# A change to a kernel

A Trainium2 kernel in raw Bass. Each change is traced through the code before it is run; then its result is given, and at the end why.

## The inputs

From the reference program:

~~~python
D_MODEL = 1024
BATCH = 1
SEQ = 512
DEPTH = 2
N_MIXERS = 2
N_RET_LAYERS = (DEPTH + N_MIXERS - 1) // N_MIXERS
N_S5_LAYERS = DEPTH // N_MIXERS
N_MOD = 9
D_FF = 2816
RET_HEADS = 4
RET_QK_DIM = D_MODEL // RET_HEADS
RET_V_DIM = 2 * D_MODEL // RET_HEADS
RET_CHUNK = 128
ROPE_THETA = 10000.0
S5_GROUP = 16
S5_GROUPS = D_MODEL // S5_GROUP
S5_STATE = 64
DT_MIN = 0.001
DT_MAX = 0.1
NORM_EPS = 1e-6
GN_EPS = 1e-5
kernel_name = "hybrid_retention_s5_macaron_adaln"
_drawn_inputs = setup_inputs
def setup_inputs(seed: int = 0) -> dict:
    key = jax.random.key(seed)
    ks = jax.random.split(key, 20)
    D, f32 = D_MODEL, jnp.float32
    G, P, K = S5_GROUPS, S5_STATE, S5_GROUP
    nrm = lambda k, shape, s: jax.random.normal(k, shape, f32) * s
    x = nrm(ks[0], (BATCH, SEQ, D), 1.0)
    c = nrm(ks[1], (BATCH, D), 1.0)
    positions = jnp.broadcast_to(jnp.arange(SEQ, dtype=jnp.int32), (BATCH, SEQ))
    ada_w = nrm(ks[2], (DEPTH, D, N_MOD * D), 0.5 * D ** -0.5)
    ada_b = nrm(ks[3], (DEPTH, N_MOD * D), 0.01)
    norm_g = 1.0 + nrm(ks[4], (DEPTH, 3, D), 0.02)
    ffn_w_in = nrm(ks[5], (DEPTH, 2, D, 2 * D_FF), D ** -0.5)
    ffn_w_out = nrm(ks[6], (DEPTH, 2, D_FF, D), D_FF ** -0.5)
    ret_in_w = 2 * RET_HEADS * RET_QK_DIM + 2 * RET_HEADS * RET_V_DIM
    ret_w_in = nrm(ks[7], (N_RET_LAYERS, D, ret_in_w), D ** -0.5)
    ret_w_out = nrm(ks[8], (N_RET_LAYERS, RET_HEADS * RET_V_DIM, D), (RET_HEADS * RET_V_DIM) ** -0.5)
    s5_a_re = -0.5 + nrm(ks[9], (N_S5_LAYERS, G, P), 0.01)
    s5_a_im = jnp.broadcast_to(math.pi * jnp.arange(P, dtype=f32), (N_S5_LAYERS, G, P))
    s5_b_re = nrm(ks[10], (N_S5_LAYERS, G, P, K), (2 * K) ** -0.5)
    s5_b_im = nrm(ks[11], (N_S5_LAYERS, G, P, K), (2 * K) ** -0.5)
    s5_c_re = nrm(ks[12], (N_S5_LAYERS, G, K, P), (2 * P) ** -0.5)
    s5_c_im = nrm(ks[13], (N_S5_LAYERS, G, K, P), (2 * P) ** -0.5)
    s5_d = nrm(ks[14], (N_S5_LAYERS, D), 1.0)
    s5_log_dt = jax.random.uniform(ks[15], (N_S5_LAYERS, G), f32,
                                   math.log(DT_MIN), math.log(DT_MAX))
    s5_w_glu = nrm(ks[16], (N_S5_LAYERS, D, 2 * D), D ** -0.5)
    final_g = 1.0 + nrm(ks[17], (D,), 0.02)
    return {"x": x, "c": c, "positions": positions,
            "ada_w": ada_w, "ada_b": ada_b, "norm_g": norm_g,
            "ffn_w_in": ffn_w_in, "ffn_w_out": ffn_w_out,
            "ret_w_in": ret_w_in, "ret_w_out": ret_w_out,
            "s5_a_re": s5_a_re, "s5_a_im": s5_a_im,
            "s5_b_re": s5_b_re, "s5_b_im": s5_b_im,
            "s5_c_re": s5_c_re, "s5_c_im": s5_c_im,
            "s5_d": s5_d, "s5_log_dt": s5_log_dt, "s5_w_glu": s5_w_glu,
            "final_g": final_g}
def setup_inputs(seed=0):
    import zlib
    import numpy as np
    out = dict(_drawn_inputs(seed))
    spreads = {}
    factors = {'ada_b': 4.287,
     'norm_g': 5.491,
     's5_a_re': 64.0,
     's5_a_im': 63.312,
     's5_b_re': 64.0,
     's5_b_im': 64.0,
     's5_c_re': 64.0,
     's5_c_im': 64.0,
     's5_log_dt': 64.0,
     'final_g': 8.185}
    for name, (base, spread) in spreads.items():
        noise = np.random.default_rng([zlib.crc32(name.encode()), seed]).standard_normal(out[name].shape)
        drawn = base * np.exp(spread * noise) if base else spread * noise
        out[name] = __import__('jax').numpy.asarray(drawn.astype(out[name].dtype))
    for name, factor in factors.items():
        out[name] = (out[name] * factor).astype(out[name].dtype)
    return out
~~~

## The kernel

This version passes the check below. Parts that the changes do not touch are left out, as marked.

~~~python
from contextlib import ExitStack, contextmanager
import numpy as np
import concourse.bass as bass
from concourse import mybir
F32 = mybir.dt.float32
F32R = mybir.dt.float32r
I32 = mybir.dt.int32
ALU = mybir.AluOpType
ACT = mybir.ActivationFunctionType
P = 128
D = 1024
L = 512
KT = D // P
TT = L // P
# ... lines 15 to 18 left out
DV = 2 * D // HEADS
CW = 256
# ... lines 21 to 29 left out
C_GLU = 134
# ... lines 31 to 33 left out
EARLY, LATE = slice(0, L // 2), slice(L // 2, L)
# ... lines 35 to 38 left out
G, NS, SK = 64, 64, 16
SC = P // SK
NC = L // SC
GB = P // SK
REC = 4 * D
R_WIN, R_YS, R_CT, R_ST, R_MT = 0, D, 2 * D, 2 * D + D // 2, 3 * D
# ... lines 45 to 54 left out
class Steps:
# ... lines 56 to 59 left out
    def __call__(self, ins):
        ins.then_inc(self.sem, 1)
# ... lines 62 to 66 left out
    def loop(self, count, per, lo=0):
# ... lines 68 to 74 left out
def build(nc, ins, out):
    pos_d = ins["positions"]
    ctx = ExitStack()
    with ctx:
# ... lines 79 to 82 left out
        place = {"end": arena_at}
        def sb(name, shape, dt=F32, at=None):
            size = 4 * int(np.prod(shape[1:]))
            if at is None:
                at = place["end"]
                place["end"] = (at + size + 31) // 32 * 32
                assert place["end"] <= nc.sbuf_usable_end, (name, place["end"])
            return nc.alloc_sbuf_tensor_at(name, shape, dt, offset=at)
        HB = 4 * KT * L
        h_at = place["end"]
        h_hi = sb("h_hi", [P, KT, L], F32R)
        h_lo = sb("h_lo", [P, KT, L], F32R)
        w_raw = [sb(f"w_raw{s}", [P, 8, CW]) for s in range(2)]
        w_hi = [sb(f"w_hi{s}", [P, 8, CW], F32R) for s in range(2)]
        w_lo = [sb(f"w_lo{s}", [P, 8, CW], F32R) for s in range(2)]
# ... lines 98 to 103 stand in the diff
        ones_d = sb("ones_d", [P, 1])
        mods = sb("mods", [P, 2 * N_MOD * KT])
        par = sb("par", [P, N_PAR])
        scale1 = sb("scale1", [P, KT])
# ... lines 108 to 117 left out
        g_at = place["end"]
# ... lines 119 to 125 left out
        pz_at = place["end"]
        pw1, pw2 = sb("pw1", [P, G, SC + 1]), sb("pw2", [P, G, SC + 1])
        pwx1, pwx2 = sb("pwx1", [P, G, SC]), sb("pwx2", [P, G, SC])
# ... lines 129 to 131 left out
        tz_at = place["end"]
        b_raw, bb_tmp = sb("b_raw", [P, 2, GB, SK]), sb("bb_tmp", [P, 2, GB, SK])
        bb = sb("bb", [P, 2, GB, SK])
        c_raw = sb("c_raw", [P, 2, GB, SK])
        assert place["end"] <= pz_at + HB
        place["end"] = pz_at + HB
        tabs = [sb(f"tabs{j}", [P, 2, G // 2, NC], F32, (g_at, gl_at)[j] + TAB_TILE * 4 * L) for j in range(2)]
        tab_tmp = sb("tab_tmp", [P, G // 2, NC // 2], F32, g_at + (TAB_TILE - 2) * 4 * L)
        us = sb("us", [P, KT, GB * NC], F32, pz_at)
        gelu_hi, gelu_lo = sb("gelu_hi", [P, KT, L], F32R, g_at + 4 * HB), sb("gelu_lo", [P, KT, L], F32R, pz_at)
        win_out = sb("win_out", [P, D], F32, g_at + 18 * 4 * L)
        lag_raw, lag_out = (sb(n, [P, P], F32, g_at + 20 * 4 * L + 4 * P * k) for k, n in enumerate(("lag_raw", "lag_out")))
        xs = sb("xs", [P, GB, SC, SK], F32, gl_at + 18 * 4 * L)
        xt = sb("xt", [P, GB, SC, SK], F32, gl_at + 20 * 4 * L)
        d_diag = sb("d_diag", [P, KT, P], F32, sq_at)
# ... lines 147 to 154 stand in the diff
        place["end"] = right + 4 * L * 5
        x_sb = sb("x_sb", [P, KT, L])
        ys = sb("ys", [P, GB, SC + 1, SK], F32, right)
        yt = sb("yt", [P, GB, SC + 1, SK], F32, right + 4 * GB * (SC + 1) * SK)
        hop_at = right + 8 * GB * (SC + 1) * SK
        spread, spread_in = sb("spread", [P, NC], F32, hop_at), sb("spread_in", [P, NC], F32, hop_at + 4 * NC)
        us_shift = sb("us_shift", [P, GB, KT], F32, hop_at + 8 * NC)
        s5_masks = sb("s5_masks", [P, SK + GB], F32, hop_at + 12 * NC)
# ... lines 163 to 170 stand in the diff
        o_n = sq[:, 0, :]
        RT = HEADS * DV // P
        v_hi, v_lo = g_hi[:, RT:RT + TT, :], g_lo[:, RT:RT + TT, :]
        q_hi, q_lo = g_hi[:, RT + TT:RT + TT + 2, :], g_lo[:, RT + TT:RT + TT + 2, :]
        slots = [s_buf[:, 0], s_buf[:, 1], sq[:, 0], sq[:, 1]]
        gy = [s_buf[:, 0], s_buf[:, 1]]
        y_in = [sq[:, 0], sq[:, 1]]
        x_spill = nc.dram_tensor("x_spill", [P, KT, L], F32, kind="Internal").ap()
        rec = nc.dram_tensor("s5_rec", [KT, P, R_MT], F32, kind="Internal").ap()
        lag_rec = nc.dram_tensor("s5_lags", [KT, P, D], F32, kind="Internal").ap()
        u_dram = nc.dram_tensor("u_dram", [KT, SC, P, NC], F32, kind="Internal").ap()
        y_dram = nc.dram_tensor("y_dram", [KT, SC, P, NC], F32, kind="Internal").ap()
        ps = ctx.enter_context(nc.psum_tensor("ps", [P, 8, L], F32))
        w_landed = [sem(f"w_landed{s}") for s in range(2)]
        w_hi_done, w_lo_done, w_used = sem("w_hi_done"), sem("w_lo_done"), sem("w_used")
# ... lines 186 to 210 left out
        score_done, masked, s_hi_done, s_lo_done = sem("score_done"), sem("masked"), sem("s_hi_done"), sem("s_lo_done")
# ... lines 212 to 224 left out
        u_out = [sem(f"u_out{r}") for r in range(2)]
        y_out, yt_in = [sem(f"y_out{r}") for r in range(2)], [sem(f"yt_in{r}") for r in range(2)]
# ... lines 227 to 229 left out
        consts_e, zeroed, decays_done = sem("consts_e"), sem("zeroed"), sem("decays_done")
        v_done, v_read, sc_done, y_done, gelu_done = sem("v_done"), sem("v_read"), sem("sc_done"), sem("y_done"), sem("gelu_done")
        a5_hi, a5_lo, gate_done = sem("a5_hi"), sem("a5_lo"), sem("gate_done")
        def raw_f32(ap):
            return ap.bitcast(F32)
        def rows(w):
# ... lines 236 to 242 left out
        def _(sp):
# ... lines 244 to 246 left out
            def load_ada(Q, l, q, h):
                for p in (2 * h, 2 * h + 1):
                    sp.wait_ge(ada_used, Q * 4 + (p + 1))
                    src = ins["ada_w"][l, bass.ds(q * 4 + p, 1)].rearrange("a p n -> (a p) n")
                    sp.dma_start(ada_raw[:, p % 2], src).then_inc(ada_landed[p % 2], 16)
            def ffn(f):
# ... lines 253 to 263 left out
                if f == 2:
                    for i in range(ADA_IN):
                        in_pair(i, i * 2 + n0, False)
                        if i == 0:
                            sp.wait_ge(h_lo_done, (HK[NORM_OF[f]] + 1) * KT)
                            sp.dma_start(d_diag[:], ins["s5_diag"]).then_inc(masks_in, 16)
                            sp.dma_start(s5_masks[:], ins["s5_masks"]).then_inc(masks_in, 16)
                        if i < KT:
                            if i:
                                sp.wait_ge(b_used, i)
                            sp.dma_start(b_raw[:], ins["s5_b"][i]).then_inc(b_in, 16)
                        if 0 < i <= KT:
                            if i > 1:
                                sp.wait_ge(c_used, i - 1)
                            sp.dma_start(c_raw[:], ins["s5_c"][i - 1]).then_inc(c_in, 16)
# ... lines 279 to 289 left out
                if f == 2:
                    sp.wait_ge(lag_done, KT)
                    sp.wait_ge(ys_stored, 16 * KT)
                    sp.dma_start(csil[:], ins["c"].broadcast_to([P, D])).then_inc(c_row_in, 16)
                with sp.Fori(0, 2) as j:
                    n, k = j * 6 + (n0 + 2 * FFN_PAIRS), 0
                    for dp in range(2):
                        for c, r in enumerate(FFN_OUT):
                            load(n + k, k, ffn_out[f][:, 8 * c:8 * c + r, bass.ds(j * 2 * CW + dp * CW, CW)])
                            k += 1
                            if a_out is not None and c:
                                Q = j * 2 + (a_out + dp)
                                load_ada(Q, *q_of(Q), c - 1)
            def retention():
                def head_chunk(h, k):
                    at = (h * CW, h * CW + D, h * DV + 2 * D, h * DV + (2 * D + CW),
# ... lines 306 to 311 left out
                def head(h):
                    head_chunk(h, 2)
                    head_chunk(h, 3)
                    sp.wait_ge(masked, h * TT + 1)
                    sp.dma_start(decay[:], ins["decay"][bass.ds(h, 1), :, :].rearrange("a p n -> (a p) n")
                                 ).then_inc(decay_in, 16)
                    sp.dma_start(lag_rec[bass.ds(h * 2, 2)], ins["s5_zero"]).then_inc(rec_zeroed, 16)
# ... lines 319 to 336 left out
            def s5():
                def glu_pair(dp):
                    for k in range(2):
                        load(dp * 2 + (C_GLU + k), k, glu_w[:, :, bass.ds(dp * CW + (D, 0)[k], CW)])
                def table(b):
                    sp.dma_start(tables[b][:, 0:R_MT], rec[b]).then_inc(tb_in[b], 16)
                    sp.dma_start(tables[b][:, R_MT:REC], lag_rec[b]).then_inc(tb_in[b], 16)
                glu_pair(0)
                sp.wait_ge(w_used, C_GLU + 1)
                sp.wait_ge(tabs_out, 64)
                sp.wait_ge(win_stored, 16 * KT)
                sp.wait_ge(lag_stored, 16 * KT * SC)
                sp.wait_ge(ys_stored, 16 * KT)
                for b in range(2, 6):
                    table(b)
                for b in range(KT):
                    sp.wait_ge(gelu_done, b + 1)
                    sp.dma_start(y_dram[b].rearrange("i (k g) c -> (i k) (g c)", g=GB), gy[b % 2]).then_inc(y_out[b % 2], 16)
                    sp.wait_ge(y_out[b % 2], 16 * (b // 2 + 1))
                    if b >= 2:
                        sp.wait_ge(a5_lo, b - 1)
                    sp.dma_start(y_in[b % 2].rearrange("p (i c) -> p i c", i=SC),
                                 y_dram[b].rearrange("i p c -> p i c")).then_inc(yt_in[b % 2], 16)
                    if b + 4 in (6, 7):
                        sp.wait_ge(y_done, b + 1)
                        table(b + 4)
                    if b == 4:
                        glu_pair(1)
                glu_pair(2)
                glu_pair(3)
            sp.dma_start(par[:], ins["par"]).then_inc(par_in, 16)
            for pr in range(2):
                sp.dma_start(x_sb[:, 2 * pr:2 * pr + 2], ins["x_t"][:, 2 * pr:2 * pr + 2]).then_inc(x_in[pr], 16)
            sp.dma_start(csil[:], ins["c"].broadcast_to([P, D])).then_inc(c_row_in, 16)
            sp.dma_start(ada_first[:, 0], ins["ada_first"][0]).then_inc(tile_in[0], 16)
            for h in range(2):
                r = slice(h * HALF, (h + 1) * HALF)
                sp.dma_start(w_raw[0][:, r], ffn_in[0][:, r, 0:CW]).then_inc(w_first[0][h], 16)
            for t in range(2, KT):
                sp.dma_start(ada_first[:, t], ins["ada_first"][t]).then_inc(tile_in[t], 16)
            sp.dma_start(sm[:, 0:2], ins["s5_a"]).then_inc(params_in, 16)
            sp.dma_start(s5_const[:], ins["s5_const"]).then_inc(params_in, 16)
            sp.dma_start(dt[:], ins["s5_log_dt"].broadcast_to([P, G])).then_inc(dt_in, 16)
            sp.dma_start(freq[:], ins["inv_freq"]).then_inc(rot_in, 16)
            sp.dma_start(pos[:], pos_d.broadcast_to([P, L])).then_inc(rot_in, 16)
# ... lines 382 to 394 left out
        def _(pool):
# ... lines 396 to 398 left out
            nc.gpsimd.memset(ones_d[:], 1.0 / D).then_inc(consts, 1)
# ... lines 400 to 412 left out
            def retention():
                with pool.Fori(0, HEADS) as h:
                    for I in range(TT):
                        pool.wait_ge(gn_var, h * TT + (I + 1))
                        nc.gpsimd.tensor_tensor(gn[:, I % 2, 1:2], gn[:, I % 2, 0:1], mhalf[:, 0:1],
                                                ALU.pow).then_inc(gn_rstd, 1)
            def s5():
# ... lines 420 to 427 stand in the diff
                    if b == US_DVE:
                        pool.wait_ge(v_done, 1)
                    elif b < 5:
# ... lines 431 to 433 left out
                    v = us[:, b].rearrange("p (g c) -> p g c", c=NC)
                    pool.wait_ge(tile_in[b], 32)
                    nc.gpsimd.tensor_tensor(v, v, spread[:].unsqueeze(1).broadcast_to([P, GB, NC]),
                                            ALU.mult).then_inc(us_scaled, 1)
# ... lines 438 to 453 left out
        def _(act):
            st = Steps(act, act_steps)
            copy = lambda o, i: nc.scalar.activation(o, i, ACT.Copy)
            def split_hi(n, k, r=8):
                act.wait_ge(w_landed[k % 2], landed(n, k))
                act.wait_ge(w_used, n)
                copy(w_hi[k % 2][:, 0:HALF, :], w_raw[k % 2][:, 0:HALF, :]).then_inc(w_hi_half, 1)
                split_hi_rest(k, r)
            def split_hi_rest(k, r=8):
                copy(w_hi[k % 2][:, HALF:r, :], w_raw[k % 2][:, HALF:r, :]).then_inc(w_hi_done, 1)
            def split_hi_half(n, k):
                act.wait_ge(w_landed[k % 2], landed(n, k))
                act.wait_ge(w_used, n)
                copy(w_hi[k % 2][:, 0:HALF, :], w_raw[k % 2][:, 0:HALF, :]).then_inc(w_hi_half, 1)
            def two_step_norm(k, shift, n, pair, late_gate=None):
                e = EARLY_AT[k]
                def square_of(t, cols, ready, count, done):
                    act.wait_ge(ready, count)
# ... lines 472 to 520 left out
            def u_tile(t):
                if t >= 2:
                    act.wait_ge(u_out[t % 2], 16 * (t // 2))
# ... lines 524 to 527 left out
                act.dma_start(u_dram[t].rearrange("j p c -> p j c"),
                              s_buf[:, t % 2].rearrange("p (j c) -> p j c", j=SC)).then_inc(u_out[t % 2], 16)
            def us_load(t):
                if t == CSIL_TILE:
                    act.wait_ge(mods_done, MODS_NEED[5])
                act.wait_ge(u_out[t % 2], 16 * (t // 2 + 1))
                act.dma_start(us[:, t], u_dram[t].rearrange("j (k g) c -> (j k) (g c)", g=GB)).then_inc(tile_in[t], 16)
# ... lines 535 to 594 left out
            def ffn(f, last=False):
                n0 = C_FFN[f]
                def in_pair(i, b=None, begun=False, stored=False, lagged=None):
# ... lines 598 to 609 left out
                    copy(g_hi[:, bass.ds(i * 2, 2), :], s_buf[:]).then_inc(g_hi_done, 1)
# ... lines 611 to 614 left out
                if f == 2:
# ... lines 616 to 619 left out
                    act.wait_ge(lag_stored, 16 * KT * SC)
# ... lines 621 to 652 left out
            def win_copy(b):
# ... lines 654 to 656 left out
                copy(win_out[:], ps[:, 4:6].rearrange("p a n -> p (a n)")).then_inc(win_copied, 1)
                act.wait_ge(win_copied, b + 1)
                act.dma_start(rec[b, :, R_WIN:R_WIN + D], win_out[:]).then_inc(win_stored, 16)
            def lag_copy(b):
                act.wait_ge(ys_done, b + 1)
                act.dma_start(rec[b, :, R_YS:R_YS + D].rearrange("p (g n) -> p g n", g=GB),
                              ys[:, :, 1:SC + 1, :].rearrange("p g d k -> p g (d k)")).then_inc(ys_stored, 16)
# ... lines 664 to 666 left out
                copy(lag_raw[:].rearrange("p (k g) -> p k g", g=GB),
                     ps[:, 6, 0:P].rearrange("p (g k) -> p k g", g=GB)).then_inc(lag_copied, 1)
            def lag_store(b):
# ... lines 670 to 672 left out
                for j in range(SC):
                    to = lag_rec[b, j * SK:(j + 1) * SK].rearrange("k (g n) -> (k g) n", n=P)
                    act.dma_start(to[:, j * SK:P], lag_out[:, 0:P - j * SK]).then_inc(lag_stored, 16)
            def sines():
# ... lines 677 to 679 left out
                nc.scalar.activation(cos[:], s_buf[:, 0], ACT.Sin).then_inc(trig_done, 1)
            def retention():
                with act.Fori(0, HEADS) as h:
                    n = h * 6 + C_RET
                    split_hi(n + 2, 2)
                    for k in range(2):
                        act.wait_ge(rot_done, h * 2 + (k + 1))
                        copy((q_hi, k_hi)[k][:, 0:2, :], s_buf[:]).then_inc(rot_hi_done, 1)
# ... lines 688 to 702 left out
                    act.wait_ge(s_lo_done, h * TT + TT)
# ... lines 704 to 708 left out
                    for pr in range(2):
                        act.wait_ge(gated, h * 2 + (pr + 1))
                        copy(g_hi[:, bass.ds(h * TT + 2 * pr, 2), :], o_t[:, 2 * pr:2 * pr + 2, :]).then_inc(a_hi_done, 1)
                    split_hi(n + 7, 7)
            def v_part(h, n, e):
                act.wait_ge(w_used, n + (e + 4))
                copy(v_hi[:, :, e * CW:(e + 1) * CW],
                     ps[:, 4 + 2 * e:6 + 2 * e].rearrange("p b (t n) -> p (b t) n", t=2)).then_inc(v_hi_done, 1)
# ... lines 717 to 747 stand in the diff
                    if dp == 0:
                        split_hi(n + 2, 0)
                    if dp == OUT_PAIRS - 1:
                        gates = lambda banks, cols: A(s_buf[:, :, cols], ps[:, banks, cols], ACT.Sigmoid).then_inc(gate_done, 1)
# ... lines 752 to 758 left out
                    A(s_buf[:], ps[:, GLU_GATE[dp % 2]], ACT.Sigmoid).then_inc(gate_done, 1)
# ... lines 760 to 763 left out
            act.sem_inc(w_hi_done, 1)
# ... lines 765 to 770 left out
            for pr in range(2, OUT_PAIRS):
                act.dma_start(x_sb[:, 2 * pr:2 * pr + 2], ins["x_t"][:, 2 * pr:2 * pr + 2]).then_inc(x_in[pr], 16)
            for h in range(2):
                r = slice(h * HALF, (h + 1) * HALF)
                act.dma_start(w_raw[1][:, r], ffn_in[0][:, r, FF:FF + CW]).then_inc(w_first[1][h], 16)
                if h == 0:
                    act.dma_start(ada_first[:, 1], ins["ada_first"][1]).then_inc(tile_in[1], 16)
# ... lines 778 to 783 left out
            for h in range(2):
                r = slice(h * HALF, (h + 1) * HALF)
                for k in range(2):
                    act.wait_ge(w_first[k][h], 16)
                    copy(w_hi[k][:, r], w_raw[k][:, r]).then_inc((w_hi_half, w_hi_done)[h], 1)
# ... lines 789 to 803 left out
        def _(dve):
            st = Steps(dve, dve_steps)
            V = nc.vector
            def split_lo(n, k, r=8):
                split_lo_half(n, k)
                split_lo_rest(n, k, r)
            def split_lo_half(n, k):
                dve.wait_ge(w_hi_half, n + 2)
                V.tensor_tensor(w_lo[k % 2][:, 0:HALF, :], w_raw[k % 2][:, 0:HALF, :],
                                raw_f32(w_hi[k % 2][:, 0:HALF, :]), ALU.subtract).then_inc(w_lo_half, 1)
            def split_lo_rest(n, k, r=8):
                dve.wait_ge(w_hi_done, n + 2)
                V.tensor_tensor(w_lo[k % 2][:, HALF:r, :], w_raw[k % 2][:, HALF:r, :],
                                raw_f32(w_hi[k % 2][:, HALF:r, :]), ALU.subtract).then_inc(w_lo_done, 1)
# ... lines 818 to 820 left out
            def ada_half(Q, h):
                for p in (2 * h, 2 * h + 1):
                    dve.wait_ge(ada_landed[p % 2], Q * 32 + (16 + 16 * (p // 2)))
                    modulation(ada_raw[:, p % 2], slice(Q * 4 + 4 * ADA_FIRST + p, Q * 4 + 4 * ADA_FIRST + p + 1)).then_inc(ada_used, 1)
                if h:
                    dve.wait_ge(ada_used, Q * 4 + 6)
# ... lines 827 to 840 left out
            def two_step_norm(k, l, s, n, pair, gated=None):
# ... lines 842 to 875 left out
                for t in range(2):
                    dve.wait_ge(early_tile, 2 * e + t + 1)
                    last_residual(t, GLU_BANKS[1][1][t] if gated else 2 + t, EARLY).then_inc(early_x, 1)
                    if t == 0:
                        dve.wait_ge(early_sq, 2 * e + 1)
                        V.tensor_tensor(acc[:, EARLY], acc[:, EARLY], sq[:, 0, EARLY], ALU.add).then_inc(early_acc, 1)
# ... lines 882 to 906 left out
                st(V.tensor_tensor(acc[:, LATE], acc[:, LATE], sq[:, 0, LATE], ALU.add))
                sum_done()
                split_lo_rest(n, 0)
                early_low(5)
                early_mult(6)
                dve.wait_ge(stat_done, k + 1)
                V.tensor_scalar(ms[:, 2:4], ps[:, 4, 2:4], NORM_EPS, None, ALU.add).then_inc(ms_done, 1)
# ... lines 914 to 920 stand in the diff
                late_mult(1)
                for t in range(2, KT):
                    late_low(t - 2)
                    late_mult(t)
                late_low(KT - 2)
                late_low(KT - 1)
                split_lo_rest(n + 1, 1)
# ... lines 928 to 952 left out
            def us_norm(k):
# ... lines 954 to 962 left out
                V.tensor_tensor(spread_in[:].rearrange("p (t c) -> p t c", c=SK),
                                k_mask.unsqueeze(1).broadcast_to(shape),
                                rstd[:].unsqueeze(2).broadcast_to(shape), ALU.mult).then_inc(spread_ready, 1)
                dve.sem_inc(xn_done, KT)
                dve.wait_ge(rbc_done, k + 1)
                st(V.tensor_copy(spread[:], ps[:, 5, 0:NC]))
                st.wait()
                dve.sem_inc(rb_ready, 1)
                shape = [P, GB, NC]
                for b in range(US_DVE):
                    v = us[:, b].rearrange("p (g c) -> p g c", c=NC)
                    dve.wait_ge(tile_in[b], 32)
# ... lines 975 to 981 stand in the diff
                st.wait()
                dve.wait_ge(stat_done, k + 1)
                V.tensor_tensor(ms[:], ms[:], ps[:, 5, 0:TT], ALU.add).then_inc(ms_done, 1)
            def final_norm(k):
# ... lines 986 to 993 left out
                for t in range(TT // 2):
                    V.tensor_scalar(x_tok[:, t], x_tok[:, t], rstd[:, t:t + 1], None, ALU.mult).then_inc(scaled_dve, 1)
            def norm_mult(t):
                V.scalar_tensor_tensor(out=slots[t % 4], in0=x_sb[:, t], scalar=scale1[:, t:t + 1], in1=ps[:, 5],
                                       op0=ALU.mult, op1=ALU.mult).then_inc(xn_done, 1)
            def norm_lo(k, t, shift):
                dve.wait_ge(h_hi_done, HK[k] * KT + t + 1)
                V.scalar_tensor_tensor(out=h_lo[:, t], in0=slots[t % 4], scalar=mods[:, shift + t:shift + t + 1],
                                       in1=raw_f32(h_hi[:, t]), op0=ALU.add, op1=ALU.subtract).then_inc(h_lo_done, 1)
            def begin():
# ... lines 1004 to 1013 left out
                def split_first(k, h):
                    r = slice(h * HALF, (h + 1) * HALF)
                    dve.wait_ge((w_hi_half, w_hi_done)[h], k + 2)
                    V.tensor_tensor(w_lo[k][:, r], w_raw[k][:, r], raw_f32(w_hi[k][:, r]),
                                    ALU.subtract).then_inc((w_lo_half, w_lo_done)[h], 1)
                def first_shift(t):
                    dve.wait_ge(tile_in[t], 16)
                    modulation(ada_first[:, t, 0], slice(t, t + 1)).then_inc(mods_ready, 1)
                def first_scale(t):
                    at = slice(KT + t, KT + t + 1)
# ... lines 1024 to 1032 left out
                V.tensor_scalar(ms[:], ps[:, 4, 0:TT], 1.0 / D, NORM_EPS, ALU.mult, ALU.add).then_inc(ms_done, 1)
# ... lines 1034 to 1149 left out
            M, A_, Sb = ALU.mult, ALU.add, ALU.subtract
# ... lines 1151 to 1263 left out
            def s5_double(j, k):
# ... lines 1265 to 1273 left out
                lo, hi, tmp = slice(0, n), slice(n, 2 * n), tab_tmp[:, :, 0:n]
# ... lines 1275 to 1370 left out
            def retention():
                dve.wait_ge(spill_done, 16)
                with st.loop(HEADS, 12 + 8) as h:
                    n = h * 6 + C_RET
                    split_lo(n + 2, 2)
                    for k in range(2):
# ... lines 1377 to 1393 left out
                        hi, lo = ((q_hi, q_lo), (k_hi, k_lo))[k]
                        V.tensor_tensor(lo[:, 0:2, :], s_buf[:], raw_f32(hi[:, 0:2, :]),
                                        ALU.subtract).then_inc(rot_lo_done, 1)
# ... lines 1397 to 1411 left out
                    for pr, gate in enumerate((s_buf, sq)):
                        dve.wait_ge(silu_g_done, h * 2 + (pr + 2))
                        V.tensor_tensor(o_t[:, 2 * pr:2 * pr + 2, :], o_t[:, 2 * pr:2 * pr + 2, :], gate[:],
                                        ALU.mult).then_inc(gated, 1)
                    for pr in range(2):
                        dve.wait_ge(a_hi_done, h * 2 + (pr + 1))
                        a = bass.ds(h * TT + 2 * pr, 2)
                        V.tensor_tensor(g_lo[:, a, :], o_t[:, 2 * pr:2 * pr + 2, :], raw_f32(g_hi[:, a, :]),
                                        ALU.subtract).then_inc(a_lo_done, 1)
                    split_lo(n + 7, 7)
            def v_part_lo(h, e):
                dve.wait_ge(v_hi_done, h * 2 + (e + 1))
                V.tensor_tensor(v_lo[:, :, e * CW:(e + 1) * CW],
                                ps[:, 4 + 2 * e:6 + 2 * e].rearrange("p b (t n) -> p (b t) n", t=2),
                                raw_f32(v_hi[:, :, e * CW:(e + 1) * CW]), ALU.subtract).then_inc(v_lo_done, 1)
            def normed(h, I):
                E = h * TT + I
                pv = ps[:, 1 + I % 2]
                dve.wait_ge(pv_done, E + 1)
# ... lines 1431 to 1434 left out
                st.wait()
                V.tensor_scalar(gn[:, I % 2, 0:1], bn[:, 1, 1:2], GN_EPS, None, ALU.add).then_inc(gn_var, 1)
                dve.wait_ge(gn_rstd, E + 1)
# ... lines 1438 to 1457 stand in the diff
                def scan(b):
                    s = b % 2
                    v, ct, sn = ps[:, s], tables[b][:, R_CT:R_ST], tables[b][:, R_ST:R_MT]
                    dve.wait_ge(tb_in[b], 32)
                    dve.wait_ge(v_done, b + 1)
                    tt(tur[0:NS], v[NS:P], sn[NS:P], M)
                    tt(tur[NS:P], v[0:NS], sn[0:NS], M)
                    tt(rot[:], v, ct, M)
                    w()
                    dve.sem_inc(v_read, 1)
                    tt(rot[:], rot[:], tur[:], Sb)
# ... lines 1469 to 1476 stand in the diff
                    tt(rot[:], scanned[:], ct, M)
                    w()
                    if b >= 2:
                        dve.wait_ge(y_done, b - 1)
                    tt(v3(s_prev[s][:])[:, :, 1:NC], v3(rot[:])[:, :, 0:NC - 1], v3(tur[:])[:, :, 0:NC - 1], A_)
                    w()
                    dve.sem_inc(sc_done, 1)
                def output_lo(b):
                    dve.wait_ge(a5_hi, b + 1)
                    V.tensor_tensor(gelu_lo[:, b], y_in[b % 2], raw_f32(gelu_hi[:, b]), Sb).then_inc(a5_lo, 1)
                def gated(t, bank, cols):
                    at = KT - 2 + t
                    dve.wait_ge(gate_done, OUT_PAIRS + (cols == LATE))
                    tt(s_buf[:, t, cols], s_buf[:, t, cols], ps[:, bank, cols], M)
                    w()
                    xo = x_sb[:, at, cols].rearrange("p (c i) -> p c i", i=SC)
                    return V.scalar_tensor_tensor(out=xo, in0=s_buf[:, t, cols].rearrange("p (i c) -> p c i", i=SC),
# ... lines 1494 to 1499 stand in the diff
                output_lo(KT - 1)
                st(V.memset(acc[:], 0.0))
                set_coef(1, 1, 1.0, 36)
                for dp in range(OUT_PAIRS):
                    n = dp * 2 + C_GLU
# ... lines 1505 to 1507 left out
                    split_lo(n + 2, 0)
                    dve.wait_ge(gate_done, dp + 1)
                    for t in range(2):
                        dve.wait_ge(w_used, n + 3)
                        at = dp * 2 + t
# ... lines 1513 to 1524 left out
            for s in (w_lo_done, ada_used, ada_used, x_done, acc_done, xn_done, prod_done,
                      g_lo_done, masked, a_lo_done, v_lo_done, rot_lo_done):
                dve.sem_inc(s, 1)
            dve.sem_inc(w_lo_half, 1)
            dve.sem_inc(x_half, 1 + OUT_PAIRS)
# ... lines 1530 to 1535 stand in the diff
            ffn(1)
            ffn(2)
            us_norm(4)
# ... lines 1539 to 1542 left out
        def _(pe):
            def mm3(o, wh, wl, xh, xl, start, stop):
                nc.tensor.matmul(o, wl, xh, start=start, stop=False)
                nc.tensor.matmul(o, wh, xl, start=False, stop=False)
                return nc.tensor.matmul(o, wh, xh, start=False, stop=stop)
# ... lines 1548 to 1584 left out
            def half_chunk(k, xh, xl, r0, ts, bank, cols, first):
                s = k % 2
                for t in ts:
                    for c in range(2):
                        at = slice(c * P, (c + 1) * P)
# ... lines 1590 to 1592 left out
            def half_last(k, xh, xl, r0, r, c, bank, cols):
                s, at = k % 2, slice(c * P, (c + 1) * P)
# ... lines 1595 to 1598 left out
            def mean_of(k, ts):
                for t in ts:
                    at = slice(t * P, (t + 1) * P)
# ... lines 1602 to 1838 left out
            def values(n, e):
                pe.wait_ge(w_lo_done, n + (e + 4))
                for t in range(TT):
                    o = ps[:, 4 + 2 * e + t // 2, (t % 2) * CW:(t % 2 + 1) * CW]
                    for r in range(KT):
                        at = slice(t * P, (t + 1) * P)
# ... lines 1845 to 1847 left out
            def gate_tile(n, i, r0=0, r1=KT):
                e, c = i // 2, slice(i % 2 * P, (i % 2 + 1) * P)
                if i % 2 == 0 and r0 == 0:
                    pe.wait_ge(w_lo_done, n + (e + 6))
                for r in range(r0, r1):
                    m = mm3(ps[:, 4 + i], w_hi[e][:, r, c], w_lo[e][:, r, c], h_hi[:, r], h_lo[:, r], r == 0, r == KT - 1)
                if i % 2:
                    m.then_inc(w_used, 1)
# ... lines 1856 to 1863 stand in the diff
                pe.wait_ge(o_t_done, h * TT + (I + 1))
# ... lines 1865 to 1878 stand in the diff
                    else:
                        pe.wait_ge(us_pool, b - US_DVE + 1)
                    pe.wait_ge(tb_in[b], 32)
# ... lines 1882 to 1903 stand in the diff
                    for k, banks in enumerate((GLU_BANKS[0][0], GLU_BANKS[0][1])):
                        for c in range(2):
                            at = slice(c * P, (c + 1) * P)
                            m = mm3(ps[:, banks[c]], w_hi[k][:, t, at], w_lo[k][:, t, at], gelu_hi[:, t], gelu_lo[:, t],
# ... lines 1908 to 1910 left out
                def glu_tiles(k, ts, c, bank, cols):
                    cs = slice(0, NC // 2) if cols == EARLY else slice(NC // 2, NC)
                    at = slice(c * P, (c + 1) * P)
# ... lines 1914 to 1918 left out
                def last_glu_pair(n):
# ... lines 1920 to 1936 left out
                    glu_tiles(0, range(5, KT), 0, gate[0], LATE)
                    glu_tiles(0, range(0, 4), 1, gate[1], LATE)
                    pe.wait_ge(early_rstd, e + 1)
                    roots_of(range(0, 2), 5).then_inc(early_rbc, 1)
# ... lines 1941 to 1962 stand in the diff
                pe.wait_ge(gelu_done, KT)
                for dp in range(1, OUT_PAIRS):
                    n = dp * 2 + C_GLU
                    if dp >= 2:
# ... lines 1967 to 2026 left out
def shape_constants():
# ... lines 2028 to 2031 left out
    decay = np.where(c >= j, np.exp(log_gamma[:, None, None] * np.maximum(c - j, 0)), 0.0)
# ... lines 2033 to 2038 left out
def kernel(**inputs):
# ... lines 2040 to 2043 left out
    arrays, ins = {}, {}
    inputs = lay_out(inputs)
    for name, a in [(n, inputs[n]) for n in _INS] + list(shape_constants().items()):
        a = _np.ascontiguousarray(a)
        arrays[f"in_{name}"] = a
        ins[name] = nc.dram_tensor(f"in_{name}", a.shape, mybir.dt.from_np(a.dtype), kind="ExternalInput").ap()
# ... lines 2050 to 2053 left out
~~~

## The check

Each version is built for the chip and then run in the instruction-level simulator with its race detector on. The run must end, and the outputs must be finite and agree with the reference within bounds. A version can fail by a data race, a semaphore race, a deadlock, NaN or inf, wrong values, a read of memory that it has not written, or a refusal by the build. The simulator fills memory that was never written with NaN and refuses most reads of bytes that still belong to an earlier tile.

## Change 1, to the kernel above

~~~diff
--- before.py
+++ after.py
@@ -98,6 +98,7 @@
         s_buf = sb("s_buf", [P, 2, L])
         sq_at = place["end"]
         sq = sb("sq", [P, 2, L])
+        acc_at = place["end"]
         acc = sb("acc", [P, L])
         ident = sb("ident", [P, P])
         ones = sb("ones", [P, 1])
@@ -147,8 +148,8 @@
         tb = [sb("tb0", [P, REC], F32, h_at), sb("tb1", [P, REC], F32, h_at + HB)]
         tb += [sb(f"tb{2 + k}", [P, REC], F32, g_at + k * HB) for k in range(4)]
         tables = [*tb, tb[2], tb[3]]
-        rot, tur, scanned, decays = (sb(n, [P, L], F32, g_at + 5 * HB + 4 * L * k)
-                                     for k, n in enumerate(("rot", "tur", "scanned", "decays")))
+        rot, tur, scanned = (sb(n, [P, L], F32, g_at + 5 * HB + 4 * L * k)
+                             for k, n in enumerate(("rot", "tur", "scanned")))
         right = place["end"]
         ada_raw = sb("ada_raw", [P, 2, D])
         csil = sb("csil", [P, D], F32, tz_at)
@@ -163,8 +164,26 @@
         k_mask, g_mask = s5_masks[:, 0:SK], s5_masks[:, SK:SK + GB]
         hop_to = sb("hop_to", [P, 2, SC, SK], F32, right + 4 * D)
         s_prev = [sb(f"s_prev{r}", [P, L], F32, right + 4 * L * r) for r in range(2)]
+        zeros_at, decays_at = right + 4 * D + 2 * 4 * SC * SK, (g_at + 5 * HB + 4 * L * 3, right + 4 * D + 2 * 4 * SC * SK + 4 * NC)
+        zeros = sb("zeros", [P, NC], F32, zeros_at)
+        decays = [sb(f"decays{r}", [P, L], F32, decays_at[r]) for r in range(2)]
+        assert decays_at[1] + 4 * L <= hop_at
+        to_zeros = [(zeros_at - right) // 4 - L * r for r in range(2)]
+        s_prev_on = [sb(f"s_prev_on{r}", [P, 2 * to_zeros[r]], F32, right + 4 * L * r) for r in range(2)]
+        us_to_zeros = (zeros_at - pz_at) // 4
+        us_on = sb("us_on", [P, 2 * us_to_zeros], F32, pz_at)
         decay, sin, cos = (sb(n, [P, L], F32, right + 4 * L * k) for k, n in enumerate(("decay", "sin", "cos")))
         s_lo, s_hi = (sb(n, [P, L], F32R, right + 4 * L * (3 + k)) for k, n in enumerate(("s_lo", "s_hi")))
+        s1_hi, s1_lo = sb("s1_hi", [P, 3 * P], F32R, acc_at), sb("s1_lo", [P, 3 * P], F32R, tz_at + 4 * D)
+        assert tz_at + 4 * D + 4 * 3 * P <= pz_at + HB
+        def score_span(J):
+            W = (TT - J) * P
+            if J == 1:
+                return s1_hi[:, 0:W], s1_lo[:, 0:W]
+            c = 2 * P if J == 3 else 0
+            return s_hi[:, c:c + W], s_lo[:, c:c + W]
+        def score_tile(J, I):
+            return tuple(s[:, (I - J) * P:(I - J + 1) * P] for s in score_span(J))
         pos, ang = sb("pos", [P, L], I32, right + 4 * L * 4), sb("ang", [P, L], F32, right + 4 * L * 4)
         o_t = sb("o_t", [P, TT, L], F32, right + 4 * L * 5)
         k_lo, k_hi = (sb(n, [P, 2, L], F32R, right + 4 * L * (9 + 2 * k)) for k, n in enumerate(("k_lo", "k_hi")))
@@ -420,8 +439,9 @@
                 pool.wait_ge(params_in, 32)
                 pool.wait_ge(mods_done, MODS_NEED[5])
                 pool.wait_ge(xn_done, 4 * KT + 2)
-                nc.gpsimd.memset(decays[:].rearrange("p (g c) -> p g c", c=NC)[:, :, 0:1], 0.0).then_inc(zeroed, 1)
-                for t in s_prev:
+                for t in decays:
+                    nc.gpsimd.memset(t[:].rearrange("p (g c) -> p g c", c=NC)[:, :, 0:1], 0.0).then_inc(zeroed, 1)
+                for t in (*s_prev, zeros):
                     nc.gpsimd.memset(t[:], 0.0).then_inc(zeroed, 1)
                 pool.wait_ge(rb_ready, 1)
                 for b in range(US_DVE, KT):
@@ -717,31 +737,32 @@
             def turned_output(h, I):
                 act.wait_ge(o_turned, h * TT + (I + 2))
                 copy(o_t[:, :, I * P:(I + 1) * P], ps[:, 3].rearrange("p (t n) -> p t n", t=TT)).then_inc(o_t_done, 1)
-            def scores_hi(h, I):
-                act.wait_ge(masked, h * TT + (I + 2))
-                W = (I + 1) * P
-                copy(s_hi[:, 0:W], s_buf[:, 1, 0:W]).then_inc(s_hi_done, 1)
+            def scores_hi(h, J):
+                act.wait_ge(masked, h * TT + (J + 2))
+                copy(score_span(J)[0], s_buf[:, 1, 0:(TT - J) * P]).then_inc(s_hi_done, 1)
             def s5():
                 A = nc.scalar.activation
                 def y_hi(b):
                     act.wait_ge(yt_in[b % 2], 16 * (b // 2 + 1))
                     copy(gelu_hi[:, b], y_in[b % 2]).then_inc(a5_hi, 1)
                 def decays_of(b):
-                    copy(decays[:].rearrange("p (g c) -> p g c", c=NC)[:, :, 1:NC],
+                    copy(decays[b % 2][:].rearrange("p (g c) -> p g c", c=NC)[:, :, 1:NC],
                          rho[:, b * GB:(b + 1) * GB].unsqueeze(2).broadcast_to([P, GB, NC - 1])).then_inc(decays_done, 1)
                 decays_of(0)
-                for t in range(KT - 2, KT):
-                    us_load(t)
+                decays_of(1)
                 for b in range(KT):
-                    if b + 1 < KT:
+                    if b + 2 < KT:
                         act.wait_ge(sc_done, b + 1)
-                        decays_of(b + 1)
-                    if b:
-                        y_hi(b - 1)
+                        decays_of(b + 2)
                     act.wait_ge(y_done, b + 1)
                     if b >= 2:
                         act.wait_ge(y_out[b % 2], 16 * (b // 2))
                     A(gy[b % 2], ps[:, 4 + 2 * (b % 2)], ACT.Gelu_apprx_tanh).then_inc(gelu_done, 1)
+                    if b == 1:
+                        for t in range(KT - 2, KT):
+                            us_load(t)
+                    if b:
+                        y_hi(b - 1)
                 y_hi(KT - 1)
                 for dp in range(OUT_PAIRS):
                     n = dp * 2 + C_GLU
@@ -914,7 +935,8 @@
                 early_mult(7)
                 early_low(6)
                 early_low(7)
-                st(V.memset(acc[:], 0.0))
+                if k != 1:
+                    st(V.memset(acc[:], 0.0))
                 split_lo_half(n + 1, 1)
                 dve.wait_ge(rbc_done, k + 1)
                 late_mult(0)
@@ -975,7 +997,7 @@
                     st(V.tensor_tensor(v, v, spread[:].unsqueeze(1).broadcast_to(shape), ALU.mult))
                     st.wait()
                     V.tensor_tensor(v, v, us_shift[:, :, b].unsqueeze(2).broadcast_to(shape), ALU.add).then_inc(us_dve, 1)
-                split_lo(C_GLU + 1, 1)
+                split_lo_half(C_GLU + 1, 1)
             def mean_square(k):
                 dve.wait_ge(stat_part, k)
                 st(V.tensor_scalar(ms[:], ps[:, 4, 0:TT], NORM_EPS, None, ALU.add))
@@ -1438,20 +1460,16 @@
                 dve.wait_ge(o_turned, E + 1)
                 V.tensor_scalar(o_n, pv, bn[:, 1, 0:1], gn[:, I % 2, 1:2],
                                 ALU.subtract, ALU.mult).then_inc(o_normed, 1)
-            def scores_masked(h, I):
-                E = h * TT + I
-                W = (I + 1) * P
+            def scores_masked(h, J):
+                E = h * TT + J
+                W = (TT - J) * P
+                hi, lo = score_span(J)
                 dve.wait_ge(score_done, E + 1)
-                if I == 0:
+                if J == 0:
                     dve.wait_ge(decay_in, h * 16 + 16)
-                for J in range(I + 1):
-                    c = (I - J) * P
-                    ins = V.tensor_tensor(s_buf[:, 1, J * P:(J + 1) * P], ps[:, 0, J * P:(J + 1) * P],
-                                          decay[:, c:c + P], ALU.mult)
-                ins.then_inc(masked, 1)
+                V.tensor_tensor(s_buf[:, 1, 0:W], ps[:, 0, 0:W], decay[:, 0:W], ALU.mult).then_inc(masked, 1)
                 dve.wait_ge(s_hi_done, E + 1)
-                V.tensor_tensor(s_lo[:, 0:W], s_buf[:, 1, 0:W], raw_f32(s_hi[:, 0:W]),
-                                ALU.subtract).then_inc(s_lo_done, 1)
+                V.tensor_tensor(lo, s_buf[:, 1, 0:W], raw_f32(hi), ALU.subtract).then_inc(s_lo_done, 1)
             def s5():
                 w = st.wait
                 v3 = lambda t: t.rearrange("p (g c) -> p g c", c=NC)
@@ -1469,8 +1487,8 @@
                     w()
                     dve.wait_ge(decays_done, b + 1)
                     if b == 0:
-                        dve.wait_ge(zeroed, 3)
-                    st(V.tensor_tensor_scan(scanned[:], decays[:], rot[:], 0.0, M, A_))
+                        dve.wait_ge(zeroed, 5)
+                    st(V.tensor_tensor_scan(scanned[:], decays[s][:], rot[:], 0.0, M, A_))
                     w()
                     tt(tur[0:NS], scanned[NS:P], sn[NS:P], M)
                     tt(tur[NS:P], scanned[0:NS], sn[0:NS], M)
@@ -1494,6 +1512,8 @@
                                                   scalar=coef[:, at:at + 1], in1=xo, op0=M, op1=A_)
                 for b in range(KT):
                     scan(b)
+                    if b == 0:
+                        split_lo_rest(C_GLU + 1, 1)
                     if b >= 2:
                         output_lo(b - 2)
                 output_lo(KT - 2)
@@ -1530,6 +1550,7 @@
             begin()
             ffn(0)
             retention()
+            st(V.memset(acc[:], 0.0))
             set_coef(0, 1, 1.0, 18)
             dve.wait_ge(back_done, 16)
             out_phase(C_RET_OUT, RET_OUT, OUT_PAIRS * 2, begun=True, early=(2, 0, 2))
@@ -1856,8 +1877,7 @@
             def weighted(h, I):
                 pe.wait_ge(s_lo_done, h * TT + (I + 1))
                 for J in range(I + 1):
-                    at = slice(J * P, (J + 1) * P)
-                    m = mm3(ps[:, 1 + I % 2], s_hi[:, at], s_lo[:, at], v_hi[:, J], v_lo[:, J], J == 0, J == I)
+                    m = mm3(ps[:, 1 + I % 2], *score_tile(J, I), v_hi[:, J], v_lo[:, J], J == 0, J == I)
                 m.then_inc(pv_done, 1)
             def turn(h, I):
                 pe.wait_ge(o_normed, h * TT + (I + 1))
@@ -1865,14 +1885,19 @@
                 for t in range(TT):
                     m = nc.tensor.transpose(ps[:, 3, t * P:(t + 1) * P], o_n[:, t * P:(t + 1) * P], ident[:])
                 m.then_inc(o_turned, 1)
-            def scores(h, I):
-                Q = slice(I * P, (I + 1) * P)
-                for J in range(I + 1):
-                    K = slice(J * P, (J + 1) * P)
-                    for t in range(2):
-                        m = mm3(ps[:, 0, K], k_hi[:, t, K], k_lo[:, t, K], q_hi[:, t, Q], q_lo[:, t, Q], t == 0, t == 1)
+            def scores(h, J):
+                K, Q = slice(J * P, (J + 1) * P), slice(J * P, L)
+                for t in range(2):
+                    m = mm3(ps[:, 0, 0:(TT - J) * P], k_hi[:, t, K], k_lo[:, t, K], q_hi[:, t, Q], q_lo[:, t, Q],
+                            t == 0, t == 1)
                 m.then_inc(score_done, 1)
             def s5():
+                def two_groups(g):
+                    return slice(g * NC, min(g + 2, GB) * NC)
+                def and_zeros(rows, at, zeros_from, g):
+                    if g == GB - 1:
+                        return rows[:, at:at + NC]
+                    return rows[:, at:2 * zeros_from - at].rearrange("p (a c) -> p a c", a=2)[:, :, 0:NC]
                 def states(b):
                     if b < US_DVE:
                         pe.wait_ge(us_dve, b + 1)
@@ -1882,22 +1907,22 @@
                     if b >= 2:
                         pe.wait_ge(v_read, b - 1)
                     for g in range(GB):
-                        cs = slice(g * NC, (g + 1) * NC)
+                        cs = two_groups(g)
                         m = nc.tensor.matmul(ps[:, b % 2, cs], tables[b][:, R_WIN + g * P:R_WIN + (g + 1) * P],
                                              us[:, b, cs], start=True, stop=True)
                     m.then_inc(v_done, 1)
+                def chunk_outputs(b):
+                    if b >= 2:
+                        pe.wait_ge(gelu_done, b - 1)
+                    for g in range(GB):
+                        nc.tensor.matmul(ps[:, 4 + 2 * (b % 2), two_groups(g)], tables[b][:, R_MT + g * P:R_MT + (g + 1) * P],
+                                         and_zeros(us_on, (b * GB + g) * NC, us_to_zeros, g), start=g == 0, stop=False)
                 def outputs(b):
                     s = b % 2
                     pe.wait_ge(sc_done, b + 1)
-                    if b >= 2:
-                        pe.wait_ge(gelu_done, b - 1)
                     for g in range(GB):
-                        cs = slice(g * NC, (g + 1) * NC)
-                        o = ps[:, 4 + 2 * s, cs]
-                        yw = tables[b][:, R_YS + g * P:R_YS + (g + 1) * P]
-                        nc.tensor.matmul(o, tables[b][:, R_MT + g * P:R_MT + (g + 1) * P], us[:, b, cs],
-                                         start=True, stop=False)
-                        m = nc.tensor.matmul(o, yw, s_prev[s][:, cs], start=False, stop=True)
+                        m = nc.tensor.matmul(ps[:, 4 + 2 * s, two_groups(g)], tables[b][:, R_YS + g * P:R_YS + (g + 1) * P],
+                                             and_zeros(s_prev_on[s], g * NC, to_zeros[s], g), start=False, stop=g == GB - 1)
                     m.then_inc(y_done, 1)
                 def first_glu(t):
                     pe.wait_ge(a5_lo, t + 1)
@@ -1941,22 +1966,19 @@
                     glu_tiles(0, range(4, KT), 1, gate[1], LATE).then_inc(w_used, 1)
                     glu_tiles(1, range(KT), 0, value[0], LATE).then_inc(value_half, 1)
                     glu_tiles(1, range(KT), 1, value[1], LATE).then_inc(w_used, 1)
-                def keep_busy(count):
-                    for t in range(count):
-                        nc.tensor.matmul(ps[:, 2], w_hi[1][:, t % 4, 0:P], w_hi[1][:, 0:2, :], start=True, stop=True)
-                states(0)
-                states(1)
+                for b in range(2):
+                    states(b)
+                    chunk_outputs(b)
                 for b in range(KT):
+                    outputs(b)
                     if b + 2 < KT:
                         states(b + 2)
-                    if b < 2:
-                        pe.wait_ge(w_hi_done, C_GLU + 3)
-                        keep_busy((12, 6)[b])
-                    outputs(b)
                     if b == 2:
                         pe.wait_ge(w_lo_done, C_GLU + 3)
                     if b >= 2:
                         first_glu(b - 2)
+                    if b + 2 < KT:
+                        chunk_outputs(b + 2)
                 first_glu(KT - 2)
                 first_glu(KT - 1)
                 pe.wait_ge(v_read, KT)
~~~

### Trace

1. The diff, in order.
- `acc_at` records the byte address of `acc`.
- The single `decays` tile goes. `zeros` [128,64] and `decays[0..1]` arrive, along with the long views `s_prev_on` and `us_on`.
- `s1_hi` lies on `acc` and `s1_lo` at `tz_at + 4 * D`. `score_span` and `score_tile` index them.
- Pool clears column 0 of two decay tiles, then two `s_prev`, then `zeros`: `zeroed` reaches 5.
- ACT: `scores_hi` goes by J. Decays run two blocks ahead. `us_load(6)` and `us_load(7)` move after the second gelu.
- DVE: the `acc` memset moves for k=1. `split_lo(C_GLU+1)` is cut in two. Masking becomes one instruction per J. The scan waits `zeroed` 5.
- PE: scores go by J. `states` uses double-width columns. `chunk_outputs` is split from `outputs`. `keep_busy` goes.

2. Addresses. The assignment gives `zeros_at = right + 4096 + 1024 = right + 5120` and `decays_at = (g_at + 5*HB + 6144, right + 5376)`. `zeros` covers right+5120 to 5376, and `decays1` covers 5376 to 7424. `hop_at` is right+9216, so the assert holds. `s_prev` ends at 4096 and `hop_to` at 5120, so these tiles do not overlap one another. The range does lie on `yt` and on `ada_raw[:, 1]`, so it holds older data until Pool and ACT write it.

3. Does ACT write `decays1` while `ada_raw` is live? `tz_at` is at least pz+8704 and at most pz+10752, by the new assert, so the csil tile should be 4 or 5. Its `us_load` waits `mods_done` at `MODS_NEED[5]`, and only tiles 6 and 7 moved. The placement of the earlier loads is left out, but nothing printed contradicts it. `yt` was finished before `ys_done`, for which ACT waited in `lag_copy`. This closes on the printed lines.

4. Retention. J=0 has W=512 in `s_hi[0:512]`, J=1 has 384 in `s1_hi`, J=2 has 256 in `s_hi[0:256]`, and J=3 has 128 in `s_hi[256:384]`. Tile (0,I) sits at I*128. J=2 destroys (0,0) and (0,1), last used by weighted(1). J=3 destroys (0,2), last used by weighted(2). Does an order hold? The old form rewrote `s_hi[:, 0:W]` from column 0 at every I, so it already needed the write at I to follow weighted(I-1). The callers are left out and unchanged, and that same order covers J=2, J=3 and the next head's J=0.

5. Score arithmetic. For J=1 the stationary operand is keys 128:256, the moving one queries 128:512, and the output columns are 0:384. Query tile I lands at (I-J)*128, and `decay[:, 0:384]` supplies the same offsets. The output is at most 512 fp32, one bank. Each J's group starts at t==0 and ends at t==1. Values agree.

6. `acc` under `s1_hi`: 3*128*4 = 1536 bytes inside 2048. The norm with k=1 no longer clears `acc`, but `st(V.memset(acc[:], 0.0))` follows `retention()` and precedes the early sums of `out_phase`. The last weighted read comes before the last head's normed output on DVE. `s1_lo` ends within `pz_at + HB` and clear of `csil`. No fault here.

7. `states`. g=0 writes columns 0:128, g=1 writes 64:192, g=7 writes 448:512, each with start=True. The wrong second half from g is overwritten by g+1, as TensorE matmuls complete in program order per the Trainium skill's TensorE page. The final bank is right.

8. `chunk_outputs` bits. g=0 starts and clears the bank's bits, writing 0:128 with zeros in 64:128. g=1 adds on 64:128 and overwrites 128:192, whose bits are clear. g=7 adds on 448:512. `outputs` then adds everywhere. The Trainium skill's PSUM page gives exactly this behaviour per column. `stop` comes at the last g.

9. View arithmetic. For `at`, the slice `at : 2*zeros_from - at` has two halves of `zeros_from - at`. The first 64 of half two start at `zeros_from`, which is `zeros`. For `s_prev_on[0]`, zeros_from = 1280, and for [1] it is 768. g=6 starts at 384, leaving a gap of at least 384. Columns are in bounds.

10. Cycle check. PE: states/chunk 0 and 1, outputs(0), states(2), chunk(2) waiting `gelu_done` 1. ACT gives that after `y_done` 1. At b=1, outputs(1) leads to gelu(1), then loads 6 and 7, then `y_hi(0)`. At b=2, first_glu(0) needs output_lo(0), after scan(2), whose `v_done` 3 came at b=0. `w_lo_done` comes after scan(0). states(6) at b=4 has tile 6 loaded since b=1. The last trips have no further states. No cycle.

11. Decay reuse: `decays_of(2)` waits `sc_done` 1, after scan(0). The scan waits `decays_done` b+1. `table(6)` waits `y_done` 3, after all readers of table 2. Both close.

12. Who orders the writing of `zeros` before its first read? The writer is Pool's `for t in (*s_prev, zeros): nc.gpsimd.memset(t[:], 0.0).then_inc(zeroed, 1)`, the fifth increment. The only printed wait is DVE's `dve.wait_ge(zeroed, 5)` in scan(0), which PE inherits through `sc_done` 1. That covers `outputs(0)` and its `s_prev` reads.

13. `chunk_outputs(0)` runs before `outputs(0)`. It has no wait for b<2. Before it, `states(0)` waits `us_dve` 1 and `tb_in[0]` 32. Is `us_dve` ordered after the memset? DVE does `sem_inc(xn_done, KT)`, which releases Pool's `wait_ge(xn_done, 4 * KT + 2)`: the count is 1+32 = 33 after four norms and 41 here. So the memsets begin only then. DVE goes on by `rbc_done`, a copy, `rb_ready`, and tile 0's multiply and add, none waiting on `zeroed` in the printed lines.

14. Could tile 0 be Pool's? Pool waits `v_done` 1 at b == US_DVE, which for US_DVE = 0 would block `us_pool` for states(0) in the passing version. So US_DVE is at least 1, and chunk_outputs(0) follows only DVE's tile. The issuer of tables 0 and 1 is left out; a DMA completion is not a memset completion unless its issuer waits for one. Thus the PE read of `zeros` at g=0 and Pool's write have no ordering. Pool must finish two 512-column memsets first, so the window is real. The bytes hold old data rather than unwritten memory.

15. Weighing. Retention, PSUM bits and the semaphore cycle hold up. The fault is the unordered `zeros` access between Pool and PE, present on every schedule as a missing edge. Stale finite values might also disturb y, but the detector should name the race first. The remaining doubt is an unseen ordering in the omitted PE or table-load lines. The forecast is a data race.

Verdict before the run: it fails with a data race (chance of passing: 17 in 100).

### Result

The version read memory that it had not written, or went out of bounds.

~~~text
RuntimeError: Attempt to read data for sbuf tensor us_on_133 (id: 91) accessed memory that's potentially conflicting with
  - us_98 (line 90, 
~~~

## Trying a fix

The message names a read through `us_on_133` of bytes tied to `us_98`. Its number 91 belongs to `us_on`; line 90 stands beside `us`, and the rest is cut. Change 1 allocates `us_on` over `us`, which is written by DMA, DVE and Pool, while `and_zeros` reads only through `us_on`, never written. `s_prev_on` repeats the slip over `s_prev` and `zeros`. One tensor must serve writers and reader; both views end at `zeros`, so `us`, `s_prev` and `zeros` become slices of `us_on`. Two missing orders are mended too: `chunk_outputs(0)` reads `zeros` without a wait on `zeroed` (step 14), and moving `us_load(6)` and `us_load(7)` puts their `u_out` waits of 64 after the first two Gelus, which overwrite `s_buf`, the source of those stores.

~~~diff
--- before.py
+++ after.py
@@ -139,5 +139,4 @@
         tabs = [sb(f"tabs{j}", [P, 2, G // 2, NC], F32, (g_at, gl_at)[j] + TAB_TILE * 4 * L) for j in range(2)]
         tab_tmp = sb("tab_tmp", [P, G // 2, NC // 2], F32, g_at + (TAB_TILE - 2) * 4 * L)
-        us = sb("us", [P, KT, GB * NC], F32, pz_at)
         gelu_hi, gelu_lo = sb("gelu_hi", [P, KT, L], F32R, g_at + 4 * HB), sb("gelu_lo", [P, KT, L], F32R, pz_at)
         win_out = sb("win_out", [P, D], F32, g_at + 18 * 4 * L)
@@ -164,13 +163,13 @@
         k_mask, g_mask = s5_masks[:, 0:SK], s5_masks[:, SK:SK + GB]
         hop_to = sb("hop_to", [P, 2, SC, SK], F32, right + 4 * D)
-        s_prev = [sb(f"s_prev{r}", [P, L], F32, right + 4 * L * r) for r in range(2)]
         zeros_at, decays_at = right + 4 * D + 2 * 4 * SC * SK, (g_at + 5 * HB + 4 * L * 3, right + 4 * D + 2 * 4 * SC * SK + 4 * NC)
-        zeros = sb("zeros", [P, NC], F32, zeros_at)
         decays = [sb(f"decays{r}", [P, L], F32, decays_at[r]) for r in range(2)]
         assert decays_at[1] + 4 * L <= hop_at
-        to_zeros = [(zeros_at - right) // 4 - L * r for r in range(2)]
-        s_prev_on = [sb(f"s_prev_on{r}", [P, 2 * to_zeros[r]], F32, right + 4 * L * r) for r in range(2)]
         us_to_zeros = (zeros_at - pz_at) // 4
         us_on = sb("us_on", [P, 2 * us_to_zeros], F32, pz_at)
+        us = us_on[:, 0:KT * GB * NC].rearrange("p (k n) -> p k n", k=KT)
+        s_prev_from = [(right - pz_at) // 4 + L * r for r in range(2)]
+        s_prev = [us_on[:, c:c + L] for c in s_prev_from]
+        zeros = us_on[:, us_to_zeros:us_to_zeros + NC]
         decay, sin, cos = (sb(n, [P, L], F32, right + 4 * L * k) for k, n in enumerate(("decay", "sin", "cos")))
         s_lo, s_hi = (sb(n, [P, L], F32R, right + 4 * L * (3 + k)) for k, n in enumerate(("s_lo", "s_hi")))
@@ -756,4 +755,6 @@
                         decays_of(b + 2)
                     act.wait_ge(y_done, b + 1)
+                    if b < 2:
+                        act.wait_ge(u_out[b], 16 * (KT // 2))
                     if b >= 2:
                         act.wait_ge(y_out[b % 2], 16 * (b // 2))
@@ -1913,4 +1914,6 @@
                     m.then_inc(v_done, 1)
                 def chunk_outputs(b):
+                    if b == 0:
+                        pe.wait_ge(zeroed, 5)
                     if b >= 2:
                         pe.wait_ge(gelu_done, b - 1)
@@ -1923,5 +1926,5 @@
                     for g in range(GB):
                         m = nc.tensor.matmul(ps[:, 4 + 2 * s, two_groups(g)], tables[b][:, R_YS + g * P:R_YS + (g + 1) * P],
-                                             and_zeros(s_prev_on[s], g * NC, to_zeros[s], g), start=False, stop=g == GB - 1)
+                                             and_zeros(us_on, s_prev_from[s] + g * NC, us_to_zeros, g), start=False, stop=g == GB - 1)
                     m.then_inc(y_done, 1)
                 def first_glu(t):
~~~

Writers and readers of the three ranges now share `us_on`, and each stepped view still lands on the same columns and `zeros`. `zeroed` reaches 5 before Pool waits for `rb_ready`, and each `u_out` reaches 64, so neither wait should close a cycle. The main risk is a refusal judged over the whole stepped span, where `hop_to` lies between, or a left-out use of the old tiles. A fault hidden in the retention or PSUM part is also possible. Chance of passing: 70 in 100.

The patched version stopped with an error in the simulator.

~~~text
RuntimeError: I-11462: start=False matmul into ps accumulates into some of its elements and overwrites others (their has_written bits differ): an earlier matmul of the group wrote a different footprint
~~~

### A second try, on top of the first

The `us_on` refusal is gone, and a fault that it hid likely shows. The message names instruction I-11462, a `start=False` matmul into `ps` whose elements have unlike `has_written` bits. In `chunk_outputs`, g=0 starts and sets columns 0:128; g=1 writes 64:192, adding on 64:128, bits set, and overwriting 128:192, bits clear. Every g from 1 to 6 repeats that mixture, and change 1 brought it in through `two_groups(g)` with `start=g == 0`. Step 8 counted it as sound, but the simulator refuses it. Each write needs one state of bits. Even groups first tile the bank as 0:128, 128:256, 256:384 and 384:512; odd groups then only add, and so does every g of `outputs`. `states` starts every matmul, so it never mixes.

~~~diff
--- before.py
+++ after.py
@@ -1918,5 +1918,5 @@
                     if b >= 2:
                         pe.wait_ge(gelu_done, b - 1)
-                    for g in range(GB):
+                    for g in (*range(0, GB, 2), *range(1, GB, 2)):
                         nc.tensor.matmul(ps[:, 4 + 2 * (b % 2), two_groups(g)], tables[b][:, R_MT + g * P:R_MT + (g + 1) * P],
                                          and_zeros(us_on, (b * GB + g) * NC, us_to_zeros, g), start=g == 0, stop=False)
~~~

Group 0 still starts and clears the bank; groups 2, 4 and 6 find only clear bits, and groups 1, 3, 5 and 7 find only set ones. The padded halves still contribute zero, so each column gets its own group's product. No count or address changes. What remains is a late fault in the scan, in the reuse of buffers by the left-out lines, or in the final values, none of which the stopped run had reached in full. Chance of passing: 77 in 100.

The patched version passed the check.

The run confirms that one tensor for writers and readers, together with the even-then-odd order, satisfies both refusals; it did not run on a chip. By the printed code and the chip's rules, these two edits leave the results as they were and only quiet the check. The first try's "both views end at `zeros`" is wrong: each long view is twice as wide as its distance to `zeros`, and the doubled reads take `zeros` as their second half. Every doubled matmul stays. The two added waits had no run of their own: each supplies an order that the printed lines lack, but a left-out line may already supply it, so either may add more order than needed. The one on `u_out` holds the first two Gelus until the stores have left `s_buf`.

## Why change 1 failed

The first rule comes from the check: most reads of bytes that were written under one tensor are refused when they go through another that is allocated over them, and this matmul's read through `us_on` was one. `us[:, b, cs]` and `s_prev[s][:, cs]` obeyed it before the change, for they read under the writers' names. Both names reach the same partitions and offsets, so this aliasing alone would not harm a chip by the code's arithmetic. Only the checker objects to it.

The second rule comes from the simulator's message: in this kernel, one matmul with `start=False` must find its whole output either set or clear. Before the change, each g began its own 64 columns with `start=True` and then added on exactly those columns, so the footprints agreed. By the Trainium skill's PSUM page the chip decides column by column, which is what step 8 used; its values hold, but the simulator is stricter than that.

The trace in hindsight. Step 9 stopped short. Its arithmetic and its "Columns are in bounds" are right, but it checked only the offsets of the long views; no step asked under which name their bytes were written. Step 2's "these tiles do not overlap one another" also left out `s_prev_on` and `us_on`, which deliberately cover `s_prev`, `us` and `zeros`. The allocations at `pz_at` and `right + 4 * L * r`, with no write to either `_on` name in the added lines, showed the refusal before the run.

Step 8 listed the very mixture that the simulator later refused, and judged only the values.

The race of steps 12 to 14 has support in the printed lines: `chunk_outputs(0)` had no wait on `zeroed`. The patched version adds `pe.wait_ge(zeroed, 5)` and does not have it. No run reported this race. Step 15's ranking of it first failed because neither refusal was considered. The moved `us_load(6)` and `us_load(7)` also took their `u_out` waits past the first two Gelus; step 10 followed the loads and not what those waits had guarded.

To carry over. When a change adds a second allocation over live bytes to form a wider access pattern, check that each read uses the tensor through which those bytes were written, as well as the offsets and the waits. When it widens accumulating matmuls so that their outputs overlap, check also that each one finds its columns all set or all clear.
